# A change to a kernel

A Trainium2 kernel in raw Bass. Each change is traced through the code before it is run; then its result is given, and at the end why.

## The inputs

From the reference program:

~~~python
D_MODEL = 1024
BATCH = 1
SEQ = 256
DEPTH = 2
D_FF = 2816
FFN_RESID = 0.5
EPS = 1e-6
GM_WIDTH = 512
GM_GROUPS = 4
GM_GROUP_DIM = GM_WIDTH // GM_GROUPS
GM_CHUNK = 128
MLA_HEADS = 8
MLA_Q_RANK = 384
MLA_KV_RANK = 256
MLA_NOPE = 64
MLA_ROPE = 32
MLA_QK_DIM = MLA_NOPE + MLA_ROPE
MLA_V = 64
MLA_WIDTH = MLA_HEADS * MLA_V
ROPE_THETA = 10000.0
Q_BLOCK = 128
SSD_HEADS = 8
SSD_HEAD_DIM = 64
SSD_INNER = SSD_HEADS * SSD_HEAD_DIM
SSD_GROUPS = 2
SSD_STATE = 128
SSD_CONV = 4
SSD_CHUNK = 128
SSD_CONV_DIM = SSD_INNER + 2 * SSD_GROUPS * SSD_STATE
N_BRANCH = 3
BRANCH_WIDTH = 512
IN_WIDTHS = (2 * GM_WIDTH, MLA_Q_RANK, MLA_KV_RANK, MLA_ROPE, SSD_INNER, SSD_CONV_DIM, SSD_HEADS, N_BRANCH * D_MODEL)
IN_COLS = sum(IN_WIDTHS)
IN_OFFSETS = tuple(int(v) for v in np.cumsum(IN_WIDTHS)[:-1])
GRID_W = 64
CTX_LEN = 256
N_MIXERS = 4
MIX_RET, MIX_NAT, MIX_POOL, MIX_SWA = 0, 1, 2, 3
N_RET = len(range(MIX_RET, DEPTH, N_MIXERS))
NEG_INF = -1e30
ROPE_BASE = 10000.0
def setup_inputs(seed=0):
    out = dict(first_inputs(seed))
    for name, value in second_inputs(seed + 1).items():
        if name != "x":
            out[name + "_2"] = value
    return out
def setup_inputs(seed=0):
    import zlib
    import numpy as np
    out = dict(_drawn_inputs(seed))
    spreads = {}
    factors = {'gm_v_norm': 7.884,
     'mla_q_norm': 8.0,
     'mla_kv_norm': 6.185,
     'mla_q_gain': 8.0,
     'mla_k_gain': 8.0,
     'ssd_conv_b': 3.112,
     'b_mod_2': 6.347,
     'norm_g_2': 8.0,
     'ret_gn_g_2': 8.0,
     'nat_rpb_2': 64.0,
     'final_norm_g_2': 8.63}
    for name, (base, spread) in spreads.items():
        noise = np.random.default_rng([zlib.crc32(name.encode()), seed]).standard_normal(out[name].shape)
        drawn = base * np.exp(spread * noise) if base else spread * noise
        out[name] = jnp.asarray(drawn.astype(out[name].dtype))
    for name, factor in factors.items():
        out[name] = (out[name] * factor).astype(out[name].dtype)
    return out
~~~

## The kernel

This version passes the check below. Parts that the changes do not touch are left out, as marked.

~~~python
from contextlib import ExitStack
import concourse.bass as bass
from concourse import mybir
F32 = mybir.dt.float32
F32R = mybir.dt.float32r
I32 = mybir.dt.int32
ALU = mybir.AluOpType
ACT = mybir.ActivationFunctionType
AX = mybir.AxisListType.X
P = 128
D = 1024
KD = D // P
SEQ = 256
DEPTH = 2
DFF = 2816
KF = DFF // P
GROUPS = DFF // 256
# ... lines 18 to 21 left out
NEG = -1e30
# ... lines 23 to 29 stand in the diff
PART = SLAB // 2
# ... lines 31 to 50 left out
KINDS = {
    "pe": {"projected": "xbc dtp zp uvp cqp ckvp gp bp qp kvp wop rqp rkp rvp rgp rwp nqp nkp nvp nwp",
           "turned": "turn ty xst bt wst qkt cols modtp", "scores": "sc rap", "probs_turned": "ptp nptp", "neighbour_scores": "nsp",
# ... lines 54 to 65 stand in the diff
        for kind, stages in kinds.items() for stage in stages.split()}
class Ledger:
    def __init__(self, nc, ctx, known):
# ... lines 69 to 75 stand in the diff
        return self.sems[name]
# ... lines 77 to 90 left out
    def inc(self, stage, *key, also=(), frees=None):
        name = f"{self.name}_{KIND.get((self.name, stage), stage)}"
        n = self.l.count[name] = self.l.count.get(name, 0) + 1
        for event in ((stage, *key), *also):
            self.l.events[event] = (name, n)
        if frees is not None:
            self.l.freed[frees] = (name, n)
        return self.l.sem(name), 1
    def at(self, *event):
        return self.l.value(event)
class Slabs:
    def __init__(self):
        self.items, self.index, self.parts, self.part_index = [], {}, [], {}
    def add(self, key, src, kt, n, by_columns=False):
# ... lines 105 to 116 left out
        self.halves, self.loads, self.steps, self.sums, self.rows, self.turns, self.columns = [], {}, {}, {}, {}, {}, {}
        for name, parts in MOD_PARTS.items():
# ... lines 119 to 147 left out
        for half in range(2):
# ... lines 149 to 152 left out
        for half in range(2):
            s.add((("cq", l), half), rows(m, 4 * half, 4, CQ, 384), 4, 384)
        for half in range(2):
# ... lines 156 to 164 left out
        def gate(br, n):
            wide(("g", l, br, n), m, GATES + D * br + 512 * n, 512)
        def branch(br, n):
            s.add(("b", l, br, n), rows(w["w_branch"][l, br], 0, 4, 512 * n, 512), 4, 512)
# ... lines 169 to 182 left out
        for half in range(2):
# ... lines 184 to 189 left out
        for i, part in enumerate("qk"):
            s.add(("r" + part, h), rows(m, 0, KD, 1024 * i + 256 * h, 256), KD, 256, by_columns=True)
        for i, part in enumerate("vg"):
# ... lines 193 to 199 left out
    for i, part in enumerate("qk"):
# ... lines 201 to 204 left out
    for half in range(2):
# ... lines 206 to 209 left out
def build(nc, w, consts, out, known):
    slabs = plan(w)
    mods = Modulation(slabs, w)
    with ExitStack() as ctx:
        L = Ledger(nc, ctx, known)
        base = [nc.sbuf_base + 64 & ~63]
        def place(name, shape, dt=F32, off=None):
            size = 4
            for x in shape[1:]:
                size *= x
            size = (size + 63) // 64 * 64
            if off is None:
                off = base[0]
                base[0] += size
            return nc.alloc_sbuf_tensor_at(name, list(shape), dt, offset=off)
# ... lines 225 to 228 left out
        X = place("X", [P, 4, D])
        cols = place("cols", [P, 4, P])
# ... lines 231 to 234 left out
        aff = place("aff", [P, KD, 2])
# ... lines 236 to 239 left out
        bsum = cols[:, 3, 80:96]
# ... lines 241 to 248 stand in the diff
            t = nc.alloc_sbuf_tensor_at(name, list(shape), dt, offset=A0 + off)
            return t
        xn = arena("xn", [P, 4, D], 0)
        junk_v = arena("junk_v", [P, 512], -4 * KB)
        junk_a = arena("junk_a", [P, 512], -2 * KB)
        rowt = arena("rowt", [P, 4, P], 24 * KB)
# ... lines 255 to 260 stand in the diff
        gcol = vgain[:, 0:48]
        grow = vgain[0:48, P:2 * P]
        gb = nc.alloc_sbuf_tensor_at("gb", [P, 2, D], F32, offset=A0 - 16 * KB)
        def barena(name, shape, off, dt=F32):
            return nc.alloc_sbuf_tensor_at(name, list(shape), dt, offset=B0 + off)
        xr = barena("xr", [P, 8, 259], 0)
        cv = barena("cv", [P, 8, 256], 9 * KB)
# ... lines 268 to 271 left out
        st = barena("st", [P, 512], 29 * KB)
# ... lines 273 to 277 left out
        cq = barena("cq", [P, 2, 384], 45 * KB)
        ckv = barena("ckv", [P, 2, 296], 48 * KB)
        wT = barena("wT", [P, 4, P], 51 * KB)
# ... lines 281 to 293 left out
        qkT = [barena(f"qkT{i}", [P, 512], 2 * i * KB) for i in range(3)]
        pr = barena("pr", [P, 2, 384], 51 * KB)
        pT = [barena(f"pT{i}", [P, 384], 37 * KB + 1536 * i) for i in range(2)]
        yb = barena("yb", [P, 2, 512], 75 * KB)
# ... lines 298 to 310 left out
        Y = arena("Y", [P, 4, D], 54 * KB)
# ... lines 312 to 316 left out
        nv = arena("nv", [P, 4, D], 24 * KB)
        nbias = arena("nbias", [P, 16, 6 * 64], 40 * KB)
        npT = [arena(f"npT{i}", [P, 2, 4, 256], (72 + 8 * i) * KB) for i in range(2)]
        gbn = arena("gbn", [P, 1, D], 88 * KB)
        nt = arena("nt", [P, 512], 72 * KB)
        npr = [arena(f"npr{i}", [P, 2, 512], (64 + 4 * i) * KB) for i in range(2)]
        npr += [barena(f"npr{2 + i}", [P, 2, 512], 4 * i * KB) for i in range(2)]
        fg = arena("fg", [P, D], 70 * KB)
        fo = arena("fo", [P, 2, D], 74 * KB)
# ... lines 326 to 337 stand in the diff
            return cols[:, table, row:row + n]
# ... lines 339 to 427 left out
# ... lines 428 to 435 stand in the diff
                    pe.wait_ge(*L.reader_of(L.held[u]))
                L.held[u] = key
                return bank[u]
            def mm3(ps, lh, ll, rh, rl, start, stop):
# ... lines 440 to 450 stand in the diff
                            m = pe.matmul(ps[o:o + 32, :], ones[:, 0:32], macc[c % 2][:, who if who in whos_of(c) else 0, 512 * half:512 * half + 512],
                                          start=True, stop=True, skip_group_check=True)
                    m.then_inc(*e.inc("modp", c))
# ... lines 454 to 460 stand in the diff
            def split_ready(key, part):
                pe.wait_ge(*e.at("hi", key, part))
                pe.wait_ge(*e.at("lo", key, part))
                return part_views(key, part)[1:]
            def feature_major_arriving(key, T, units, xh, xl, norm, ring):
                w = {0: split_ready(key, 0)}
                held = [new(*u, ring=ring) for u in units]
                for k in range(KD):
                    pe.wait_ge(*e.at("xT", norm, k))
                    for mc in range(2):
# ... lines 471 to 477 left out
                        if k == KD - 1:
                            also = [("used", key, mc)]
                            if len(units) == 2 or mc == 1:
# ... lines 481 to 487 stand in the diff
                u = 0
                for mc in range(2):
                    wh, wl = split_ready(key, mc)
                    if T == 512 or mc == 0:
                        ps = new(*units[u], ring=ring)
                    o = 0 if T == 512 else mc * 256
                    for k in range(KD):
                        m = mm3(ps[:, o:o + T], wh[:, k, :], wl[:, k, :], xh[:, k, 0:T], xl[:, k, 0:T],
                                k == 0, k == KD - 1)
                    if T == 512 or mc == 1:
                        m.then_inc(*e.inc(*units[u], also=[("used", key, mc)]))
# ... lines 499 to 505 stand in the diff
                        pe.wait_ge(*e.at("hidden", *hidden(k0)))
                    wh, wl = split_ready(key, part)
                    kt, n = wh.shape[1], wh.shape[2]
                    last = k0 + kt == total
                    for t in tiles:
                        if ps[t] is None:
                            ps[t] = new(*name, t, ring=ring)
                        for k in range(kt):
                            if norm and t == tiles[0]:
                                pe.wait_ge(*e.at("xT", norm, k0 + k))
                            m = mm3(ps[t][:, 0:n], xh[:, k0 + k, t * P:(t + 1) * P], xl[:, k0 + k, t * P:(t + 1) * P],
                                    wh[:, k, :], wl[:, k, :], k0 + k == 0, k0 + k == total - 1)
                        if last:
                            m.then_inc(*e.inc(*name, t, also=[("used", key, part)] if t == tiles[-1] else []))
                    if not last:
# ... lines 521 to 527 stand in the diff
# ... lines 528 to 530 left out
                    for key in keys:
                        for part in range(slabs.items[slabs.index[key]][4]):
# ... lines 533 to 540 left out
                            used = [("used", key, part)] if t == tiles[-1] else []
                            if k == total:
# ... lines 543 to 549 stand in the diff
                for key in keys[:len(keys) - by_tile]:
                    k0 = rows_by(key, name, ps, xh, xl, k0, total, norm=norm, ring=ring)
                if by_tile:
                    rows_by_tile(keys[len(keys) - by_tile:], name, ps, xh, xl, k0, total, ring, ahead_of_tile)
            def turn_in(name, T, ready):
# ... lines 555 to 559 left out
                for tiles in groups:
# ... lines 561 to 574 stand in the diff
                    for j in range(per):
                        if u * per + j >= chunks:
                            break
                        c = u * per + j
                        for t in tiles_of(T):
                            pe.wait_ge(*e.at(*ready, t))
                            m = pe.transpose(ps[:, j * T + t * P:j * T + (t + 1) * P],
                                             src[:, t, c * P:(c + 1) * P], ident)
                    m.then_inc(*e.inc("ty", name, u))
            def gate_row(l):
                pe.wait_ge(*e.at("gcol", l))
                ps = new("growp", l)
                m = pe.transpose(ps[0:48, 0:P], gcol, ident)
# ... lines 588 to 614 stand in the diff
# ... lines 615 to 618 left out
# ... lines 619 to 628 stand in the diff
                    ps = gate_banks(br, n)
# ... lines 630 to 655 stand in the diff
                    m.then_inc(*e.inc("yd", l, c))
                def head_turned(h):
# ... lines 658 to 664 stand in the diff
                                             qk[:, t, 8 * i + h, :], ident)
                    m.then_inc(*e.inc("qkt", l, h))
                def attention(i):
                    if -1 <= i < HEADS - 1:
                        head_turned(i + 1)
# ... lines 670 to 698 stand in the diff
                        turn_y(("cq", l), cq, 3, 256, ("cqn", l))
# ... lines 700 to 757 left out
                branch(0, 1, ytT[1])
# ... lines 759 to 765 stand in the diff
                m.then_inc(*e.inc("yo", l))
                gate(1, 1, 2)
# ... lines 768 to 776 stand in the diff
                gate_part(2, 1, g21, 3)
                pe.wait_ge(*e.at("yT", ("c", l), 3))
                branch(2, 0, ytT[0])
# ... lines 780 to 786 stand in the diff
# ... lines 787 to 789 left out
                        m.then_inc(*e.inc("ty", ("m", l), u))
                merged_turned(0)
                branch(2, 1, ytT[0])
# ... lines 793 to 799 stand in the diff
                pe.wait_ge(*e.at("yT", ("m", l), 3))
                rows_by((("wo", l, 0), 1), ("wop", l, 0), wo[0], *xT[256], 4, 8)
                rows_by_tile([(("wo", l, 1), 1)], ("wop", l, 1), wo[1], *xT[256], 4, 8)
# ... lines 803 to 871 left out
            for j in range(4):
# ... lines 873 to 884 stand in the diff
                                      nk[64 * s:64 * s + 64, p, 256 * half:256 * half + 256], start=True, stop=True)
                        if half:
                            m.then_inc(*e.inc("nsp", i, s))
# ... lines 888 to 894 stand in the diff
            def pair_attended(p):
                if p == 0:
                    pe.wait_ge(*e.at("nv", 1, 3))
# ... lines 898 to 904 stand in the diff
                                      npT[p % 2][:, s, j, :], start=j == 0, stop=j == 3, skip_group_check=True)
# ... lines 906 to 912 stand in the diff
                    pair_scores(i)
                if 3 <= i < 19:
# ... lines 915 to 924 stand in the diff
            rows_by((("nw", 1), 0), ("nwp", 1), nw[1], *xT[256], 2, 8, (1,))
            pe.wait_ge(*e.at("yn", 7))
            rows_by((("nw", 0), 1), ("nwp", 0), nw[0], *xT[256], 4, 8)
            rows_by_tile([(("nw", 1), 1)], ("nwp", 1), nw[1], *xT[256], 4, 8)
# ... lines 929 to 938 left out
        def ahead(until, key):
            parts = slabs.items[idx[key]][4]
            until(slabs.part_index[key, parts - 1] + NSPLIT - 1)
# ... lines 942 to 949 left out
        def _(act):
# ... lines 951 to 1024 left out
            def mod_rows(name, at):
                if (name, at) in mods.rows:
# ... lines 1027 to 1031 left out
                    act.wait_ge(*e.at("modp", c))
# ... lines 1033 to 1041 stand in the diff
                        if (g * (T // 256) + i) >= 2:
                            g2, i2 = divmod(g * (T // 256) + i - 2, T // 256)
                            act.wait_ge(*e.at("hidden", name, g2, i2))
                        A(sg[:, b, :], unit("gate", name, g, i)[:, :], ACT.Silu).then_inc(*e.inc("sg", name, g, i, frees=("gate", name, g, i)))
                    mod_rows(name, 2 * g)
# ... lines 1047 to 1059 stand in the diff
                        act.wait_ge(*e.at("growp", l))
                        A(grow, unit("growp", l)[0:48, 0:P], ACT.Copy).then_inc(*e.inc("grow", l, frees=("growp", l)))
# ... lines 1062 to 1168 left out
                def gate(br, n, step):
                    for part in range(4):
                        attention(step + part, (("g", l, br, n), part // 2), part % 2)
# ... lines 1172 to 1382 left out
        def _(dve):
# ... lines 1384 to 1523 left out
            def gate_columns(l):
                dve.wait_ge(*e.at("modc", PARTS * l + 8))
                for j in range(3):
                    for who in range(2):
# ... lines 1528 to 1533 stand in the diff
                    ahead(until, (name, "gate", g))
# ... lines 1535 to 1542 stand in the diff
                        dve.wait_ge(*e.at("up", name, g, i))
                        TT(sg[:, b, :], sg[:, b, :], unit("up", name, g, i)[:, :], ALU.mult).then_inc(*e.inc("ht", name, g, i, frees=("up", name, g, i)))
                    if T == 512 and name in MOD_PARTS and g == 7:
                        dve.wait_ge(*e.at("modp", MOD_PARTS[name][-1]))
                    for i in range(per):
                        b = (g * per + i) % 2
# ... lines 1549 to 1555 stand in the diff
                def rows(t, n=1):
                    dve.wait_ge(*e.at("down", name, n, t))
# ... lines 1558 to 1583 left out
                V.tensor_copy(cols[:, i, 0:ROWS[i]], unit("cols", i)[:, 0:ROWS[i]])\
# ... lines 1585 to 1753 left out
                    V.tensor_copy(csc, unit("csp", l, c)[:, 0:16]).then_inc(*e.inc("csc", l, c, frees=("csp", l, c)))
# ... lines 1755 to 1827 left out
                def gate(br, n, step, between=lambda part: None):
                    for part in range(4):
                        attention(step + part, (("g", l, br, n), part // 2), part % 2)
                        between(part)
# ... lines 1832 to 2081 left out
                        m = V.tensor_reduce(small[:, o + s:o + s + 1], unit("nsp", i, s)[:, 256:512], AX, ALU.max)
# ... lines 2083 to 2131 left out
            dve.wait_ge(L.sem("fg_landed"), 16)
# ... lines 2133 to 2137 left out
        def _(pool):
            e = Signals(L, "pool")
            minus_half = bsum[:, 8:9]
# ... lines 2141 to 2146 stand in the diff
                    nc.gpsimd.tensor_tensor(small[:, 8 + t:9 + t], small[:, t:t + 1], minus_half, ALU.pow)\
# ... lines 2148 to 2164 left out
            def gate(name, dst, l, j, whos, free):
                pool.wait_ge(*e.at(*free))
                pool.wait_ge(L.sem("gate_rows_written"), 16 * (l + 1))
                for who in range(whos):
                    pool.dma_start(dst[:, who, :], wide_row(gate_rows[l, j, who], D)).then_inc(L.sem("gate_landed"), 16)
                gates_read[0] += 16 * whos
                L.events[("gb", name)] = ("gate_landed", gates_read[0])
# ... lines 2172 to 2174 left out
            small_loads()
# ... lines 2176 to 2181 stand in the diff
                if l:
                    pool.wait_ge(*e.at("gvn", l - 1, 1))
                pool.wait_ge(*e.at("modtp", MOD_PARTS["f1", l][-1]))
# ... lines 2185 to 2196 left out
                rstd(("qk", l, 1), small[:, 240:256], small[:, 224:240], 16)
# ... lines 2198 to 2208 stand in the diff
            pool.dma_start(rcst[:, :], consts["rcst"]).then_inc(L.sem("rcst_landed"), 16)
# ... lines 2210 to 2215 left out
            def three_heads(t, n):
                y, x = stripe(Y, n, t), stripe(X, n, t)
                pool.wait_ge(*e.at("Y", 2, n, t))
                nc.gpsimd.tensor_tensor(y, y, stripe(gbm, n, t // 2), ALU.mult).then_inc(*e.inc("Yg", 2, n, t))
                pool.wait_ge(*e.at("Yg", 2, n, t))
                nc.gpsimd.tensor_tensor(x, x, y, ALU.add).then_inc(*e.inc("X3", "r", t, n))
            pool.wait_ge(*e.at("gb", ("r",)))
            for n in range(2):
# ... lines 2224 to 2231 stand in the diff
            rpb = w["nat_rpb_2"]
            after = [("nqp", 3), ("nkp", 1, 1), ("nkp", 3, 1), ("nvp", 0, 3)]
            for q4 in range(4):
# ... lines 2235 to 2243 left out
                bv = nbias[:, 4 * q4:4 * q4 + 4, :].rearrange("p h (a c) -> p (h a) c", c=64)
# ... lines 2245 to 2251 stand in the diff
_INS = ["x", "positions", "ffn1_norm", "ffn1_w_in", "ffn1_w_out", "mix_norm", "w_in", "gm_v_norm", "gm_w_s", "gm_b_s",
# ... lines 2253 to 2267 left out
    first = np.clip(c - 8, 0, 48)
# ... lines 2269 to 2303 left out
~~~

## The check

Each version is built for the chip and then run in the instruction-level simulator with its race detector on. The run must end, and the outputs must be finite and agree with the reference within bounds. A version can fail by a data race, a semaphore race, a deadlock, NaN or inf, wrong values, a read of memory that it has not written, or a refusal by the build. The simulator fills memory that was never written with NaN and refuses most reads of bytes that still belong to an earlier tile.

## Change 1, to the kernel above

~~~diff
--- before.py
+++ after.py
@@ -23,7 +23,10 @@
 UV, CQ, CKV, ZC, XBC, DT, GATES = 0, 1024, 1408, 1696, 2208, 3232, 3240
 BANKS = 8
 SHORT, LONG = (0, 1, 2, 3), (4, 5, 6, 7)
+PAIRS, DOWNS, TURNS, MODS, PARAMS = (0, 1, 2, 3, 4, 5), (2, 3, 4, 5), (0, 1, 2, 3, 6, 7, 4, 5), (6, 7), (6, 7, 4)
 ALL, TURNED, VALUES = tuple(range(8)), (4, 5), (6, 7)
+RINGS = {"all": ALL, "short": SHORT, "long": LONG, "turned": TURNED, "values": VALUES, "pairs": PAIRS, "downs": DOWNS,
+         "turns": TURNS, "mods": MODS, "params": PARAMS}
 NRAW = 3
 NSPLIT = 4
 SLAB = 2048
@@ -54,12 +57,12 @@
            "attended": "op nop rop", "scan_sums": "csb csp cbp spp", "scan_out": "yd stp yo"},
     "act": {"projection_kept": "xr z uv cq ckv xs btok q kv rqc rkc rv rg Y0 nq nk nv gate_rows",
             "columns_hi": "xv xh yh qkT pT rah", "gate_row": "grow", "parameters": "sincos lge alog scc_half scc", "mod_rows": "modrow",
-            "probs": "pr npr", "probs_kept": "npT", "attended_hi": "yna", "scan": "cv dte expE expc st wexp", "squares": "ssa xn qkq"},
+            "lows_kept": "glow ulow", "probs": "pr npr", "probs_kept": "npT", "attended_hi": "yna", "scan": "cv dte expE expc st wexp", "squares": "ssa xn qkq"},
     "dve": {"parameters": "cols_copied angles lgx lg ctx_ready modc", "columns_hi": "xhv", "columns_lo": "xT yT ral rvl", "attended_lo": "yn",
             "scan_in": "dtr dtn conv daU csc dec wlog rope", "scan_weights": "diff_half cbm MT xdd ra",
             "scan_rows": "yd_in yo_in yc gvn cqn ckn ya qkr rn ry",
             "merged": "merged mtmp", "attention_max": "nmax nnm", "probs_scaled": "nps", "attended": "yb_head",
-            "residual": "X X3 sgg nt Y Yg", "mean_square": "ms", "gate_cols": "gcol", "norm_cols": "aff wT"},
+            "residual": "X X3 sgg nt Y Yg", "mean_square": "ms", "gate_cols": "gcol", "norm_cols": "aff wT", "sums_kept": "gsum usum"},
     "pool": {"rstd": "rstd", "three_heads": "Yg X3", "padding": "xr0", "keys_rope": "kpe", "bias": "nbias"},
 }
 KIND = {(engine, stage): kind for engine, kinds in KINDS.items()
@@ -69,7 +72,7 @@
         self.nc, self.ctx, self.known = nc, ctx, known
         self.events, self.count, self.sems = {}, {}, {}
         self.bank_of, self.freed, self.params = {}, {}, 16
-        self.held, self.units = {}, {ring: 0 for ring in (ALL, SHORT, LONG, TURNED, VALUES)}
+        self.held, self.units = {}, dict.fromkeys(RINGS, 0)
     def sem(self, name):
         if name not in self.sems:
             self.sems[name] = self.ctx.enter_context(self.nc.semaphore(name))
@@ -241,8 +244,9 @@
         gate_rows = nc.dram_tensor("gate_rows", [DEPTH, 3, 2, D], F32, kind="Internal").ap()
         R0 = base[0]
         KB = 1024
-        xT = {512: (place("xTh", [P, KD, 512], F32R), place("xTl", [P, KD, 512], F32R)),
-              256: (place("xTh256", [P, KD, 256], F32R, off=R0), place("xTl256", [P, KD, 256], F32R, off=R0 + 8 * KB))}
+        xT = {512: (place("xTh", [P, KD, 512], F32R), place("xTl", [P, KD, 512], F32R))}
+        xT256 = place("xT256", [P, KD, 2, 256], F32R, off=R0)
+        xT[256] = xT256[:, :, 0, :], xT256[:, :, 1, :]
         A0 = base[0]
         B0 = A0 - 16 * KB
         def arena(name, shape, off, dt=F32):
@@ -255,6 +259,8 @@
         hh = arena("hh", [P, KF * 512], 0, F32R)
         hl = arena("hl", [P, KF * 512], 44 * KB, F32R)
         sg = arena("sg", [P, 2, 512], 88 * KB)
+        us = arena("us", [P, 2, 512], 66 * KB)
+        glow, ulow = arena("glow", [P, 512], 70 * KB), arena("ulow", [P, 512], 22 * KB)
         mraw = [arena(f"mraw{i}", [P, 2, D], (28 + 8 * i) * KB) for i in range(2)]
         macc = [arena(f"macc{i}", [P, 2, D], (72 + 8 * i) * KB) for i in range(2)]
         modrow = vgain
@@ -326,12 +332,17 @@
         ident = cst[:, C_IDENT:C_IDENT + P]
         upper = cst[:, C_U:C_U + P]
         ones = cst[:, C_ONES:C_ONES + P]
-        bank = [ctx.enter_context(nc.psum_tensor(f"bank{i}", [P, 512], F32)) for i in range(BANKS)]
+        banks = ctx.enter_context(nc.psum_tensor("bank", [P, BANKS, 512], F32))
+        bank = [banks[:, i, :] for i in range(BANKS)]
         mod_landed = [ctx.enter_context(nc.semaphore(f"mod{i}_landed")) for i in range(2)]
         landed = [ctx.enter_context(nc.semaphore(f"raw{i}_landed")) for i in range(NRAW)]
         block = ctx.enter_context(nc.Block())
         def unit(*key):
             return bank[L.known.bank_of[key]] if L.known else bank[0]
+        def halves_of(*key):
+            u = L.known.bank_of[(*key, 0)] if L.known else 0
+            both = banks[:, u:u + 2, :].rearrange("p m (a t) -> p m a t", a=2)
+            return both[:, :, 0, :], both[:, :, 1, :]
         def rY(h):
             return rY3 if h == 3 else (rYh, rYl)
         def col(table, row, n=1):
@@ -428,8 +439,8 @@
         @block.tensor
         def _(pe):
             e = Signals(L, "pe")
-            def new(*key, ring=ALL):
-                u = ring[L.units[ring] % len(ring)]
+            def new(*key, ring="all"):
+                u = RINGS[ring][L.units[ring] % len(RINGS[ring])]
                 L.units[ring] += 1
                 L.bank_of[key] = u
                 if u in L.held:
@@ -440,11 +451,12 @@
                 pe.matmul(ps, lh, rh, start=start, stop=False, skip_group_check=True)
                 pe.matmul(ps, lh, rl, start=False, stop=False, skip_group_check=True)
                 return pe.matmul(ps, ll, rh, start=False, stop=stop, skip_group_check=True)
-            def mod_sums(name, at):
+            def mod_sums(name, at, T):
+                ring = "mods" if T == 256 else "all"
                 if (name, at) in mods.sums:
                     c = mods.sums[name, at]
                     pe.wait_ge(*e.at("mod_step", c, KD - 1))
-                    ps = new("modp", c)
+                    ps = new("modp", c, ring=ring)
                     for half in range(2):
                         for who in range(2):
                             o = 64 * half + 32 * who
@@ -454,7 +466,7 @@
                 if (name, at) in mods.turns:
                     c = mods.turns[name, at]
                     pe.wait_ge(*e.at("modrow", c))
-                    ps = new("modtp", c)
+                    ps = new("modtp", c, ring=ring)
                     for j in range(4):
                         m = pe.transpose(ps[:, j * P:(j + 1) * P], modrow[:, j * P:(j + 1) * P], ident)
                     m.then_inc(*e.inc("modtp", c))
@@ -481,7 +493,28 @@
                                 m.then_inc(*e.inc(*units[mc % len(units)], also=also))
                             else:
                                 m.then_inc(*e.inc(*also[0]))
-            def feature_major(key, T, units, xh, xl, norm=None, ring=ALL):
+            def mm2(ps, k, wh, wl):
+                x = xT256[:, k, :, :].rearrange("p a t -> p (a t)")
+                pe.matmul(ps[:, :], wh[:, k, :], x, start=k == 0, stop=False, skip_group_check=True)
+                return pe.matmul(ps[:, 256:512], wl[:, k, :], xT256[:, k, 0, :], start=False, stop=k == KD - 1,
+                                 skip_group_check=True)
+            def feature_pairs(key, u, norm=None):
+                w, ps = {}, {}
+                order = [(mc, k) for mc in range(2) for k in range(KD)]
+                if norm:
+                    order = [(0, 0), (0, 1), (1, 0), (1, 1)] + [(mc, k) for k in range(2, KD) for mc in range(2)]
+                for mc, k in order:
+                    if norm and mc == 0:
+                        pe.wait_ge(*e.at("xT", norm, k))
+                    if mc not in w:
+                        w[mc] = split_ready(key, mc)
+                        ps[mc] = new(*u, mc, ring="pairs")
+                    m = mm2(ps[mc], k, *w[mc])
+                    if k == KD - 1 and mc == 0:
+                        m.then_inc(*e.inc("used", key, mc))
+                    elif k == KD - 1:
+                        m.then_inc(*e.inc(*u, also=[("used", key, mc)]))
+            def feature_major(key, T, units, xh, xl, norm=None, ring="all"):
                 if norm:
                     feature_major_arriving(key, T, units, xh, xl, norm, ring)
                     return
@@ -499,7 +532,7 @@
                         u += 1
                     else:
                         m.then_inc(*e.inc("used", key, mc))
-            def rows_by(key, name, ps, xh, xl, k0, total, parts=None, hidden=None, norm=None, ring=ALL):
+            def rows_by(key, name, ps, xh, xl, k0, total, parts=None, hidden=None, norm=None, ring="all"):
                 tiles = sorted(ps)
                 for part in parts or range(slabs.items[slabs.index[key]][4]):
                     if hidden:
@@ -521,7 +554,7 @@
                         m.then_inc(*e.inc("used", key, part))
                     k0 += kt
                 return k0
-            def rows_by_tile(keys, name, ps, xh, xl, k0, total, ring=ALL, ahead_of_tile=lambda t: None):
+            def rows_by_tile(keys, name, ps, xh, xl, k0, total, ring="all", ahead_of_tile=lambda t: None):
                 tiles = sorted(ps)
                 for t in tiles:
                     ahead_of_tile(t)
@@ -543,7 +576,7 @@
                                 m.then_inc(*e.inc(*name, t, also=used))
                             elif used:
                                 m.then_inc(*e.inc("used", key, part))
-            def token_major(keys, name, tiles, xh, xl, by_tile=0, ring=ALL, norm=None, ahead_of_tile=lambda t: None):
+            def token_major(keys, name, tiles, xh, xl, by_tile=0, ring="all", norm=None, ahead_of_tile=lambda t: None):
                 ps = dict.fromkeys(tiles)
                 total = sum(slabs.items[slabs.index[k]][2] for k in keys)
                 k0 = 0
@@ -561,14 +594,14 @@
                     for half in range(2):
                         ks = range(4 * half, 4 * half + 4)
                         if len(ps) < KD:
-                            ps += [new("turn", name, k) for k in ks]
+                            ps += [new("turn", name, k, ring="turns" if T == 256 or name == ("g1", 0) else "all") for k in ks]
                         for t in tiles:
                             pe.wait_ge(*e.at(*ready, t, half))
                             for k in ks:
                                 m = pe.transpose(ps[k][:, t * P:(t + 1) * P], xn[:, t, k * P:(k + 1) * P], ident)
                                 if t == order[-1]:
                                     m.then_inc(*e.inc("turn", name, k))
-            def turn_y(name, src, chunks, T, ready, ring=ALL):
+            def turn_y(name, src, chunks, T, ready, ring="all"):
                 per = 512 // T
                 for u in range((chunks + per - 1) // per):
                     ps = new("ty", name, u, ring=ring)
@@ -588,27 +621,34 @@
                 m.then_inc(*e.inc("growp", l))
             def ffn(name, T):
                 turn_in(name, T, ("xn", name))
+                L.units["pairs"] = 0
+                if name == ("g1", 0):
+                    L.units["all"] = 0
                 for g in range(GROUPS):
                     for half, part in enumerate(("gate", "up")):
                         if g == 9 and half == 1 and name in GATES_OF:
                             gate_row(GATES_OF[name])
-                        feature_major((name, part, g), T, [(part, name, g, i) for i in range(T // 256)], *xT[T],
-                                      norm=name if g + half == 0 else None)
+                        first = name if g + half == 0 else None
+                        if T == 256:
+                            feature_pairs((name, part, g), (part, name, g), first)
+                        else:
+                            feature_major((name, part, g), T, [(part, name, g, i) for i in range(2)], *xT[T], norm=first)
                         if name == ("f1", 0) and g + half == 0:
                             turn_parameters()
-                        mod_sums(name, 2 * g + half)
+                        mod_sums(name, 2 * g + half, T)
                 hv = (hh[:, 0:KF * T].rearrange("p (k t) -> p k t", t=T),
                       hl[:, 0:KF * T].rearrange("p (k t) -> p k t", t=T))
+                ring = "downs" if T == 256 else "all"
                 for n in range(2):
                     ps = dict.fromkeys(tiles_of(T))
                     k0 = 0
                     for d in range(6 if n == 0 else 4):
                         k0 = rows_by((name, "down", n, d), ("down", name, n), ps, *hv, k0, KF,
-                                     hidden=(lambda k: (name, k // 2, T // 256 - 1)) if n == 0 else None)
-                        mod_sums(name, 22 + 6 * n + d)
-                rows_by_tile([(name, "down", 1, d) for d in (4, 5)], ("down", name, 1), ps, *hv, k0, KF)
+                                     hidden=(lambda k: (name, k // 2, T // 256 - 1)) if n == 0 else None, ring=ring)
+                        mod_sums(name, 22 + 6 * n + d, T)
+                rows_by_tile([(name, "down", 1, d) for d in (4, 5)], ("down", name, 1), ps, *hv, k0, KF, ring=ring)
             def turn_rows(i):
-                ps = new("cols", i)
+                ps = new("cols", i, ring="params" if i else "all")
                 m = pe.transpose(ps[:, 0:ROWS[i]], rowt[0:ROWS[i], i, :], ident[0:ROWS[i], 0:ROWS[i]])
                 m.then_inc(*e.inc("cols", i))
             def turn_parameters():
@@ -619,10 +659,10 @@
             turn_rows(0)
             def mixers(l):
                 nm = ("mx", l)
-                def project(name, units, norm=None):
-                    token_major([((name, l), 0), ((name, l), 1)], units, range(2), *xT[256], norm=norm)
+                def project(name, units, norm=None, ring="all"):
+                    token_major([((name, l), 0), ((name, l), 1)], units, range(2), *xT[256], norm=norm, ring=ring)
                 def gate_banks(br, n):
-                    return {t: new("gp", l, br, n, t, ring=LONG if br else ALL) for t in range(2)}
+                    return {t: new("gp", l, br, n, t, ring="long" if br else "all") for t in range(2)}
                 def gate_part(br, n, ps, part):
                     rows_by((("g", l, br, n), part // 2), ("gp", l, br, n), ps, *xT[256], 2 * part, 8, (part % 2,))
                 def gate(br, n, step=-6):
@@ -630,26 +670,26 @@
                     for part in range(4):
                         gate_part(br, n, ps, part)
                         attention(step + part)
-                def branch(br, n, yT, ring=SHORT):
+                def branch(br, n, yT, ring="short"):
                     token_major([("b", l, br, n)], ("bp", l, br, n), range(2), *yT, ring=ring)
                 def scan_sums(c):
                     pe.wait_ge(*e.at("daU", l, c))
                     for h2 in range(2):
-                        ps = new("csb", l, c, h2, ring=VALUES if c else ALL)
+                        ps = new("csb", l, c, h2, ring="values" if c else "all")
                         m = pe.matmul(ps[:, :], ones, E_[:, 4 * h2:4 * h2 + 4, :], start=True, stop=True)
                         m.then_inc(*e.inc("csb", l, c, h2))
-                    ps = new("csp", l, c, ring=TURNED if c else ALL)
+                    ps = new("csp", l, c, ring="turned" if c else "all")
                     m = pe.matmul(ps[:, 0:8], upper, small[:, 32 + 8 * c:40 + 8 * c], start=True, stop=True)
                     m = pe.matmul(ps[:, 8:16], ones, small[:, 32 + 8 * c:40 + 8 * c], start=True, stop=True)
                     m.then_inc(*e.inc("csp", l, c))
-                    ps = new("cbp", l, c, ring=TURNED if c else ALL)
+                    ps = new("cbp", l, c, ring="turned" if c else "all")
                     for g in range(2):
                         m = pe.matmul(ps[:, g * P:(g + 1) * P], cv[:, 4 + g, c * P:(c + 1) * P],
                                       cv[:, 6 + g, c * P:(c + 1) * P], start=True, stop=True)
                     m.then_inc(*e.inc("cbp", l, c))
                 def scan_inside(c):
                     pe.wait_ge(*e.at("MT", l, c))
-                    ps = new("yd", l, c, ring=SHORT if c else ALL)
+                    ps = new("yd", l, c, ring="short" if c else "all")
                     for h in range(8):
                         m = pe.matmul(ps[:, h * 64:(h + 1) * 64], E_[:, h, :], xdt[:, h * 64:(h + 1) * 64],
                                       start=True, stop=True)
@@ -658,7 +698,7 @@
                     if h == 0:
                         for t in range(2):
                             pe.wait_ge(*e.at("qkr", l, t))
-                    ps = new("qkt", l, h, ring=SHORT)
+                    ps = new("qkt", l, h, ring="short")
                     for i in range(2):
                         for t in range(2):
                             m = pe.transpose(ps[0:QK, 256 * i + t * P:256 * i + (t + 1) * P],
@@ -670,29 +710,31 @@
                     if 0 <= i < HEADS:
                         h = i
                         pe.wait_ge(*e.at("qkT", l, h))
-                        ps, a = new("sc", l, h, ring=SHORT), qkT[h % 3]
+                        ps, a = new("sc", l, h, ring="short"), qkT[h % 3]
                         m = pe.matmul(ps[:, 0:P], a[0:QK, 0:P], a[0:QK, 256:384], start=True, stop=True)
                         m = pe.matmul(ps[:, 256:512], a[0:QK, P:256], a[0:QK, 256:512], start=True, stop=True)
                         m.then_inc(*e.inc("sc", l, h))
                     if 1 <= i <= HEADS:
                         h = i - 1
                         pe.wait_ge(*e.at("pr", l, h))
-                        ps = new("ptp", l, h, ring=SHORT)
+                        ps = new("ptp", l, h, ring="short")
                         for j in range(3):
                             m = pe.transpose(ps[:, j * P:(j + 1) * P], pr[:, h % 2, j * P:(j + 1) * P], ident)
                         m.then_inc(*e.inc("ptp", l, h))
                     if 2 <= i < HEADS + 2:
                         h = i - 2
                         pe.wait_ge(*e.at("pT", l, h))
-                        ps, a = new("op", l, h, ring=SHORT), pT[h % 2]
+                        ps, a = new("op", l, h, ring="short"), pT[h % 2]
                         v0, v1 = (vv[:, t, h, :] for t in range(2))
                         m = pe.matmul(ps[:, 0:64], a[:, 0:P], v0, start=True, stop=True)
                         m = pe.matmul(ps[:, 64:128], a[:, P:2 * P], v0, start=True, stop=False)
                         m = pe.matmul(ps[:, 64:128], a[:, 2 * P:3 * P], v1, start=False, stop=True)
                         m.then_inc(*e.inc("op", l, h))
                 turn_in(nm, 256, ("xn", nm))
-                project("cq", ("cqp", l), nm)
-                project("ckv", ("ckvp", l))
+                L.units["pairs"] = 0
+                project("cq", ("cqp", l), nm, ring="pairs")
+                project("ckv", ("ckvp", l), ring="pairs")
+                L.units["all"] = 4
                 for i in range(4):
                     feature_major(("xbc", l, i), 256, [("xbc", l, i)], *xT[256])
                     if i == 1:
@@ -759,7 +801,7 @@
                 gate(1, 0, -2)
                 scan_inside(1)
                 pe.wait_ge(*e.at("st", l))
-                ps = new("yo", l, ring=SHORT)
+                ps = new("yo", l, ring="short")
                 for g in range(2):
                     m = pe.matmul(ps[:, g * 256:(g + 1) * 256], cv[:, 6 + g, P:2 * P],
                                   st[:, g * 256:(g + 1) * 256], start=True, stop=True)
@@ -768,9 +810,9 @@
                 gate(2, 0, 6)
                 g21 = gate_banks(2, 1)
                 gate_part(2, 1, g21, 0)
-                turn_y(("b", l), yb, 4, 256, ("yb", l), SHORT)
+                turn_y(("b", l), yb, 4, 256, ("yb", l), "short")
                 gate_part(2, 1, g21, 1)
-                turn_y(("c", l), z, 4, 256, ("yc", l), SHORT)
+                turn_y(("c", l), z, 4, 256, ("yc", l), "short")
                 pe.wait_ge(*e.at("yT", ("b", l), 1))
                 branch(1, 0, ytT[1])
                 gate_part(2, 1, g21, 2)
@@ -780,7 +822,7 @@
                 branch(1, 1, ytT[1])
                 def merged_turned(n):
                     for u in range(2 * n, 2 * n + 2):
-                        ps = new("ty", ("m", l), u, ring=LONG)
+                        ps = new("ty", ("m", l), u, ring="long")
                         for j in range(2):
                             for t in range(2):
                                 pe.wait_ge(*e.at("mg", l, n, t))
@@ -793,7 +835,7 @@
                 pe.wait_ge(*e.at("yT", ("m", l), 1))
                 wo = {}
                 for n in range(2):
-                    wo[n] = {t: new("wop", l, n, t, ring=SHORT) for t in range(2)}
+                    wo[n] = {t: new("wop", l, n, t, ring="short") for t in range(2)}
                     rows_by((("wo", l, n), 0), ("wop", l, n), wo[n], *xT[256], 0, 8)
                     if n == 0:
                         merged_turned(1)
@@ -873,12 +915,12 @@
                 feature_major(("nq", j), 256, [("nqp", j)], *xT[512], norm=("n",) if j == 0 else None)
             for j in range(4):
                 feature_major(("nk", j), 512, [("nkp", j, i) for i in range(2)], *xT[512])
-            token_major([(("nv", 0), 0), (("nv", 0), 1)], ("nvp", 0), range(4), *xT[512], ring=LONG)
+            token_major([(("nv", 0), 0), (("nv", 0), 1)], ("nvp", 0), range(4), *xT[512], ring="long")
             pe.wait_ge(*e.at("nq", 3))
             pe.wait_ge(*e.at("nk", 3, 1))
             def pair_scores(i):
                 p, t = divmod(i, 2)
-                ps = [new("nsp", i, s, ring=SHORT) for s in range(2)]
+                ps = [new("nsp", i, s, ring="short") for s in range(2)]
                 for half in range(2):
                     for s in range(2):
                         m = pe.matmul(ps[s][:, 256 * half:256 * half + 256], nq[64 * s:64 * s + 64, p, t * P:(t + 1) * P],
@@ -888,7 +930,7 @@
             def pair_turned(i):
                 for s in range(2):
                     pe.wait_ge(*e.at("nps", i, s))
-                    ps = new("nptp", i, s, ring=TURNED)
+                    ps = new("nptp", i, s, ring="turned")
                     for j in range(4):
                         m = pe.transpose(ps[:, j * P:(j + 1) * P], npr[i % 4][:, s, j * P:(j + 1) * P], ident)
                     m.then_inc(*e.inc("nptp", i, s))
@@ -898,7 +940,7 @@
                 for t in range(2):
                     for s in range(2):
                         pe.wait_ge(*e.at("npT", 2 * p + t, s))
-                ps = new("nop", p, ring=VALUES)
+                ps = new("nop", p, ring="values")
                 for j in range(4):
                     for s in range(2):
                         m = pe.matmul(ps[64 * s:64 * s + 64, 0:256], nv[:, j, (2 * p + s) * 64:(2 * p + s) * 64 + 64],
@@ -906,7 +948,7 @@
                 m.then_inc(*e.inc("nop", p))
             for i in range(2):
                 pair_scores(i)
-            token_major([(("nv", 1), 0), (("nv", 1), 1)], ("nvp", 1), range(4), *xT[512], ring=LONG)
+            token_major([(("nv", 1), 0), (("nv", 1), 1)], ("nvp", 1), range(4), *xT[512], ring="long")
             nw = {}
             for i in range(2, 20):
                 if i < 16:
@@ -915,10 +957,10 @@
                     pair_turned(i - 3)
                 if i == 17:
                     pe.wait_ge(*e.at("yn", 3))
-                    nw[0] = {t: new("nwp", 0, t, ring=SHORT) for t in range(2)}
+                    nw[0] = {t: new("nwp", 0, t, ring="short") for t in range(2)}
                     rows_by((("nw", 0), 0), ("nwp", 0), nw[0], *xT[256], 0, 8)
                 if i == 18:
-                    nw[1] = {t: new("nwp", 1, t, ring=SHORT) for t in range(2)}
+                    nw[1] = {t: new("nwp", 1, t, ring="short") for t in range(2)}
                     rows_by((("nw", 1), 0), ("nwp", 1), nw[1], *xT[256], 0, 8, (0,))
                 if i >= 5 and i % 2:
                     pair_attended((i - 5) // 2)
@@ -1033,9 +1075,20 @@
                     if c:
                         act.wait_ge(*e.at("modtp", c - 1))
                     A(modrow[:, :], unit("modp", c)[:, :], ACT.Copy).then_inc(*e.inc("modrow", c, frees=("modp", c)))
+            def low_half(dst, part, name, g, stage, summed):
+                act.wait_ge(*e.at(part, name, g))
+                if g:
+                    act.wait_ge(*e.at(summed, name, g - 1))
+                A(dst.rearrange("p (m t) -> p m t", m=2), halves_of(part, name, g)[1], ACT.Copy).then_inc(*e.inc(stage, name, g))
+                L.freed[(part, name, g, 1)] = L.events[(stage, name, g)]
             def ffn(name, T, nxt):
                 for g in range(GROUPS):
-                    for i in range(T // 256):
+                    if T == 256:
+                        ahead(until, (name, "gate", g))
+                        low_half(glow, "gate", name, g, "glow", "gsum")
+                        act.wait_ge(*e.at("gsum", name, g))
+                        A(sg[:, g % 2, :], sg[:, g % 2, :], ACT.Silu).then_inc(*e.inc("sg", name, g, 0))
+                    for i in range(T // 256 if T == 512 else 0):
                         ahead(until, (name, "gate", g))
                         act.wait_ge(*e.at("gate", name, g, i))
                         b = (g * (T // 256) + i) % 2
@@ -1047,13 +1100,15 @@
                     if name == ("f1", 0):
                         parameters(g)
                     ahead(until, (name, "up", g))
+                    if T == 256:
+                        low_half(ulow, "up", name, g, "ulow", "usum")
                     for i in range(T // 256):
                         b = (g * (T // 256) + i) % 2
                         o = (g * (T // 256) + i) * 512
                         act.wait_ge(*e.at("ht", name, g, i))
                         if T == 512 and name in MOD_PARTS and g == 7 and i == 0:
                             act.wait_ge(*e.at("mod_step", MOD_PARTS[name][-1], KD - 1))
-                        A(hh[:, o:o + 512], sg[:, b, :], ACT.Copy).then_inc(*e.inc("hhi", name, g, i))
+                        A(hh[:, o:o + 512], (sg if T == 512 else us)[:, b, :], ACT.Copy).then_inc(*e.inc("hhi", name, g, i))
                     mod_rows(name, 2 * g + 1)
                     if g == 9 and name in GATES_OF:
                         l = GATES_OF[name]
@@ -1528,6 +1583,13 @@
                         m = TS(gcol[:, 16 * j + 8 * who:16 * j + 8 * who + 8],
                                modc[:, l, (j * 3 + 2) * 8:(j * 3 + 3) * 8, who], 1.0 if j == 1 else 0.5, None, ALU.mult)
                 m.then_inc(*e.inc("gcol", l))
+            def summed(dst, low, part, name, g, kept, stage):
+                dve.wait_ge(*e.at(kept, name, g))
+                if stage == "usum" and g >= 2:
+                    dve.wait_ge(*e.at("hidden", name, g - 2, 0))
+                TT(dst.rearrange("p (m t) -> p m t", m=2), halves_of(part, name, g)[0],
+                   low.rearrange("p (m t) -> p m t", m=2), ALU.add).then_inc(*e.inc(stage, name, g))
+                L.freed[(part, name, g, 0)] = L.events[(stage, name, g)]
             def ffn(name, T, l=0, j=0, whos=(), nxt=None):
                 per = T // 256
                 for g in range(GROUPS):
@@ -1535,8 +1597,15 @@
                     if name == ("f1", 0):
                         parameters(g)
                     mod_steps(name, 2 * g)
+                    if T == 256:
+                        summed(sg[:, g % 2, :], glow, "gate", name, g, "glow", "gsum")
                     ahead(until, (name, "up", g))
-                    for i in range(per):
+                    if T == 256:
+                        summed(us[:, g % 2, :], ulow, "up", name, g, "ulow", "usum")
+                        dve.wait_ge(*e.at("usum", name, g))
+                        dve.wait_ge(*e.at("sg", name, g, 0))
+                        TT(us[:, g % 2, :], us[:, g % 2, :], sg[:, g % 2, :], ALU.mult).then_inc(*e.inc("ht", name, g, 0))
+                    for i in range(per if T == 512 else 0):
                         b = (g * per + i) % 2
                         o = (g * per + i) * 512
                         dve.wait_ge(*e.at("sg", name, g, i))
@@ -1549,7 +1618,8 @@
                         o = (g * per + i) * 512
                         dve.wait_ge(*e.at("ht", name, g, i))
                         dve.wait_ge(*e.at("hhi", name, g, i))
-                        TT(hl[:, o:o + 512], sg[:, b, :], hh[:, o:o + 512].bitcast(F32), ALU.subtract).then_inc(*e.inc("hidden", name, g, i))
+                        TT(hl[:, o:o + 512], (sg if T == 512 else us)[:, b, :], hh[:, o:o + 512].bitcast(F32), ALU.subtract)\
+                            .then_inc(*e.inc("hidden", name, g, i))
                     mod_steps(name, 2 * g + 1)
                     if g == 8 and name in GATES_OF:
                         gate_columns(GATES_OF[name])
@@ -2141,6 +2211,11 @@
             def rstd(name, dst, src, n):
                 pool.wait_ge(*e.at("ms", name))
                 nc.gpsimd.tensor_tensor(dst, src, minus_half.to_broadcast([P, n]), ALU.pow).then_inc(*e.inc("rstd", name))
+            def mod_steps(name, at):
+                pass
+            def products(name):
+                for at in range(34):
+                    mod_steps(name, at)
             def norm(name, T):
                 for t in tile_order(name, T):
                     pool.wait_ge(*e.at("ms", name, t))
@@ -2176,6 +2251,7 @@
             for l in range(DEPTH):
                 if l:
                     norm(("f1", l), 256)
+                products(("f1", l))
                 norm(("mx", l), 256)
                 pool.wait_ge(*e.at("turn", ("mx", l), KD - 1))
                 nc.gpsimd.memset(xr[:, :, 0:3], 0.0).then_inc(*e.inc("xr0", l))
@@ -2198,11 +2274,16 @@
                 for c in range(2):
                     rstd(("yc", l, c), small[:, 218:220], small[:, 216:218], 2)
                 norm(("f2", l), 256)
+                products(("f2", l))
+            def steps(name):
+                for at in range(34):
+                    mod_steps(name, at)
             def gate_rows_out(l):
                 pool.wait_ge(*e.at("grow", l))
                 pool.dma_start(gate_rows[l].rearrange("j w (k p) -> (j w k) p", p=P), grow[:, :])\
                     .then_inc(L.sem("gate_rows_written"), 16)
             norm(("g1", 0), 512)
+            steps(("g1", 0))
             gate_rows_out(0)
             gate(("g1", 0), gb, 0, 0, 2, ("up", ("g1", 0), GROUPS - 1, 1))
             norm(("r",), 512)
@@ -2224,8 +2305,10 @@
                 for t in range(4):
                     three_heads(t, n)
             norm(("g2", 0), 512)
+            steps(("g2", 0))
             gate(("g2", 0), gb, 0, 2, 2, ("up", ("g2", 0), GROUPS - 1, 1))
             norm(("g1", 1), 512)
+            steps(("g1", 1))
             gate_rows_out(1)
             gate(("g1", 1), gb, 1, 0, 2, ("up", ("g1", 1), GROUPS - 1, 1))
             norm(("n",), 512)
@@ -2245,7 +2328,9 @@
                 nc.gpsimd.tensor_tensor(bv, bv, mask, ALU.add).then_inc(*e.inc("nbias", q4))
             gate(("n",), gbn, 1, 1, 1, ("nvp", 0, 3))
             norm(("g2", 1), 256)
-            gate(("g2", 1), gb, 1, 2, 1, ("up", ("g2", 1), GROUPS - 1, 0))
+            products(("g2", 1))
+            gate(("g2", 1), gb, 1, 2, 1, ("up", ("g2", 1), GROUPS - 1))
+            pool.wait_ge(*e.at("gsum", ("g2", 1), GROUPS - 1))
             pool.dma_start(fg[:, :], wide_row(w["final_norm_g_2"], D)).then_inc(L.sem("fg_landed"), 16)
             norm(("last",), 256)
     return L
~~~

### Trace

1. Hunks in diff order.
 - Rings become names; `PAIRS`, `DOWNS`, `TURNS`, `MODS`, `PARAMS` are added.
 - Semaphore kinds `lows_kept` (ACT) and `sums_kept` (DVE) are added.
 - `xT[256]` becomes two views of one tile `xT256`.
 - `us`, `glow`, `ulow` are placed in the arena.
 - PSUM becomes one tensor of 8 banks, with `halves_of`.
 - PE gets `mm2` and `feature_pairs`; `mod_sums`, turns, downs and parameter turns change ring.
 - Mixers: `L.units["pairs"] = 0`, then `cq` and `ckv` take `"pairs"`, then `L.units["all"] = 4`; the other edits rename rings.
 - ACT gets `low_half`; Silu works in place on `sg`; `hhi` reads `us` for T=256.
 - DVE gets `summed`, and the product goes to `us`.
 - Pool gets loops over an empty `mod_steps`, a renamed `up` event and a `gsum` wait before the `fg` DMA.

2. Space. `xT256` is 8·2·256·4 = 16 KB at R0, the bytes of the two old tiles. At T=256, `hh` uses 22·256·4 = 22 KB (0 to 22) and `hl` 44 to 66. `ulow` is 22 to 24, `rowt` starts at 24, `mraw` is 28 to 44, `us` 66 to 70, `glow` 70 to 72, `macc` 72 to 88, `sg` 88 to 92. None of these ranges overlaps another. Arena lines left out may use 22 to 24 or 66 to 72; that cannot be judged.

3. Earlier tenants: `npr[0]` and `npr[1]` (64 to 72) and `Y` (54 to 70) lie under `us` and `glow` before `("g2", 1)`. PE reads `npr` in `pair_turned`, and its later `turn` and gate matmuls precede every `glow` write through `act.wait_ge(*e.at(part, name, g))`. Matmuls complete in program order by the Trainium skill's TensorE page, so the `npr` reads are finished.

4. Later tenant: `fg` is 70 to 74 and overlaps `glow`. Pool now waits for `gsum` at g=10, which DVE signals after its last read of `glow`. That also follows ACT's last write.

5. Arithmetic of `mm2`. The first matmul gives wh·xh in columns 0:256 and wh·xl in 256:512; the second adds wl·xh to 256:512. Adding the halves gives mm3's three products. `start=k == 0` falls on the 512-wide matmul, so both halves are overwritten first. Each mc has its own bank, so interleaving at the norm call cannot clear the other's bits. The moving width is 512 and the output one bank, both legal. Columns 0:256 never get a stop flag. The PSUM page says `last_mm` has no effect, and the calls carry `skip_group_check=True`.

6. Are the two banks adjacent? `L.units["pairs"] = 0` follows `turn_in`, and every `feature_pairs` takes two: gate 0 gives 0,1; up 0 gives 2,3; gate 1 gives 4,5; up 1 gives 0,1; gate 10 (pair number 20) gives 4,5; up 10 (21) gives 0,1. The norm order reaches mc=0 first, so half 0 has the even bank. `banks[:, u:u+2, :]` reads the right pair.

7. Is `freed` too early for the odd bank? `(part, name, g, 1)` is freed at `glow`, but `gsum` also reads columns 0:256 of that bank. This would be a race if someone took the odd bank first. Takers are checked.
 - Pairs: `new(*u, 0)` waits for `gsum` or `usum` of the even bank just before.
 - Downs: 2 before 3, 4 before 5, four per ffn, so the phase stays aligned.
 - Turns: 0 then 1 on entering the next phase; the g1 entry after f2 uses the same ring.
 - Params: 6, 7, 4; at that point only gate 0 holds a pair, 0,1.
 - Mods: 6 and 7 only.
 - `growp` still uses "all". In a T=256 ffn it could land on an odd bank; `GATES_OF` is left out. Pool's `gate_rows_out` calls follow the norms of `g1`, both T=512, which only suggests those ffns.

8. ACT and DVE on one bank. ACT reads the low halves, DVE the high ones. `dve.wait_ge(*e.at(kept, name, g))` puts DVE after ACT, so there is no collision. The DVE add has one PSUM input and one SBUF input, which is legal, and the output is fp32 SBUF.

9. Buffer reuse.
 - `glow` at g waits for `gsum` g−1, and `ulow` for `usum` g−1.
 - `sg[g%2]` at g=2 is rewritten by DVE; its last reader was DVE's own `ht` 0, and the Silu write came before that through the `sg` wait.
 - `us[g%2]` at g=2 waits for `hidden` 0, which itself waited for ACT's `hhi` 0.
 - The in-place product waits for `usum`, covering the same-engine read after write the DVE page warns about.
 - `hidden` waits for `ht` and `hhi`. Column layout (m, t) at offset 512g matches k=2g+m of the `hh` view.

10. Cycles. At g, ACT does glow, waits gsum, Silu, ulow, waits ht, hhi. DVE does gsum after glow, usum after ulow, ht after sg, hidden after hhi. That chain closes for g=0, 5 and 10. PE's gate g needs the pair of up g−2 and up g needs gate g−1, both already consumed. One new edge is notable: Silu g now follows DVE's `parameters(g)` and `mod_steps(name, 2 * g)`. If either waits for ACT's later `parameters(g)` or `mod_rows(name, 2 * g)`, the build hangs. Those bodies and the slot tables are left out, so nothing printed shows such a wait.

11. The two-bank `mods` ring alternates modp and modtp; each reuse waits for `modrow` or the column copy. Its spacing is in the left-out plan. No cycle is visible.

12. Names. `feature_pairs` signals `("up", name, g)`, matching `low_half` and pool's `("up", ("g2", 1), GROUPS - 1)`. `freed` keys match `new(*u, mc)`. `glow` and `ulow` share one ACT semaphore, `gsum` and `usum` one DVE semaphore, each incremented by its engine in order. The pool loops emit nothing.

13. Interleaved `xT256`. Rewriting chunk k touches different bytes than before. The normal writers follow a `turn`, which PE issues after all earlier matmuls. In the `n` phase `nvp` 1 precedes the first `nop` on PE, so `xT[512]` is no longer read when `yn` data lands. The copy code is left out.

14. Weighing. No printed line yields a fault. The riskiest new access is DVE's `gsum` read of the odd bank, freed at `glow`; the even bank's wait in `new(*u, mc, ring="pairs")`, issued first by PE, closes it. Remaining doubt is the DVE-to-ACT edge in unseen parameter and modulation code, and unseen arena tenants. The forecast is a pass.

Verdict before the run: it passes the check (chance of passing: 75 in 100).

### Result

The version passed the check. It also gave the right result on a Trainium2 chip.

## Why change 1 passed

A near version failed with a data race:

~~~text
RaceCondition: Single-core race (core 0)
WRITE(fg_159) without proper synchronization with prior op READ(glow_83) which is DVE instruction #2733, but this WRITE is only synchronized with DVE instructions through #2731. The current op is SDMA packets on SWDGE queue 0 (qPoolDynamic) engines 0,1,2,3,4,5,6,7,8,9,10,11,12,13,14,15 (#62 on engine 0).
Prior Instruction I-30029 : DVE TensorTensor wait:S[act_lows_kept]>=109 out=[dt.float32@sg_81_set:[[1024, 128], [1, 512]]] in=[dt.float32@bank_set+2048:[[4096, 128], [512, 2], [1, 256]], dt.float32@glow_83_set:[[512, 128], [1, 512]]] op=AluOpType.add  update:S[dve_sums_kept]++1
[cut]
~~~

From that version to this one:

~~~diff
--- before.py
+++ after.py
@@ -2331,4 +2331,5 @@
             products(("g2", 1))
             gate(("g2", 1), gb, 1, 2, 1, ("up", ("g2", 1), GROUPS - 1))
+            pool.wait_ge(*e.at("gsum", ("g2", 1), GROUPS - 1))
             pool.dma_start(fg[:, :], wide_row(w["final_norm_g_2"], D)).then_inc(L.sem("fg_landed"), 16)
             norm(("last",), 256)
~~~

The most delicate place is the reuse of `glow`. `fg` covers 70 to 74 KB of the arena and `glow` 70 to 72 KB, so the load of `fg` overwrites bytes that DVE's last `gsum` reads. `("up", ("g2", 1), GROUPS - 1)` says that PE has finished up 10, not that DVE has summed gate 10. That pair goes to banks 0 and 1, while gate 10 sits in 4 and 5, so PE can finish before DVE has summed gate 10. The line that closes it is `pool.wait_ge(*e.at("gsum", ("g2", 1), GROUPS - 1))`.

The near version lacks exactly that line. Its message names WRITE(fg_159) against READ(glow_83), DVE #2733, with the write ordered only through #2731. The read waits for `act_lows_kept` at 109: five T=256 feed-forwards give 110 increments, and the fifth's last `glow` is 88 + 21 = 109. Its PSUM input at +2048, counted in elements like the 512 step, is bank 4. Both fit gate 10.

ACT's write of `glow` is covered too, since `gsum` waits for it. The deciding rule comes from the message and the code: a DMA may overwrite SBUF that a compute engine has read only once the DMA's issuing engine knows that last read complete, here by a wait. The passing version also ran correctly on the chip; no chip run of the near version is shown.

The trace in hindsight. The forecast was right. Step 4 decided it: `fg` against `glow`, closed by the `gsum` wait at g=10. Steps 6 and 7 hold on recount: pair number 20 takes banks 4 and 5, number 21 takes 0 and 1, and the even bank is taken first. Step 14 named the early-freed odd bank as the riskiest access, while the near version broke at step 4's place. Steps 2, 7, 10, 11 and 13 rested partly on left-out lines: arena tenants, `GATES_OF`, the parameter and modulation bodies, the copy code. The pass settles for this build that none of them gives a reported race or a hang.

To carry over. When a new scratch buffer shares arena bytes with a later DMA destination, check that the DMA's issuing engine waits for the scratch's last reader. A wait on a matmul does not cover a DVE read later than the last DVE work that PE had waited for, directly or through another engine, as `gsum` at g=10 is here.
